# A change to a kernel

A Trainium2 kernel in raw Bass. Each change is traced through the code before it is run; then its result is given, and at the end why.

## The inputs

From the reference program:

~~~python
D_MODEL = 1024
BATCH = 1
SEQ = 1024
DEPTH = 1
MLSTM_HEADS = 4
MLSTM_HEAD_DIM = 256
MLSTM_WIDTH = MLSTM_HEADS * MLSTM_HEAD_DIM
MLSTM_CHUNK = 64
CONV_WIDTH = 4
ATTN_GROUPS = ((128, 1), (512, 4), (2048, 16))
N_GROUPS = len(ATTN_GROUPS)
HEADS_PER_GROUP = 4
ATTN_HEAD_DIM = 128
ATTN_HEADS = N_GROUPS * HEADS_PER_GROUP
ATTN_QKV_WIDTH = ATTN_HEADS * ATTN_HEAD_DIM
ATTN_OUT_WIDTH = HEADS_PER_GROUP * ATTN_HEAD_DIM
ROPE_DIM = ATTN_HEAD_DIM // 4
ROPE_THETA = 500000.0
EPS = 1e-6
IN_SPLITS = (MLSTM_WIDTH, MLSTM_WIDTH, MLSTM_WIDTH, MLSTM_WIDTH, MLSTM_HEADS, MLSTM_HEADS,
             ATTN_QKV_WIDTH, ATTN_QKV_WIDTH, ATTN_QKV_WIDTH, ATTN_OUT_WIDTH, D_MODEL, D_MODEL)
IN_WIDTH = sum(IN_SPLITS)
kernel_name = 'hybrid_mlstm_dilated_attn_block'
_drawn_inputs = setup_inputs
def setup_inputs(seed: int = 0) -> dict:
    key = jax.random.key(seed)
    ks = jax.random.split(key, 20)
    f32 = jnp.float32
    def nrm(k, shape, s):
        return jax.random.normal(k, shape, f32) * s
    x = nrm(ks[0], (BATCH, SEQ, D_MODEL), 1.0)
    c = nrm(ks[1], (BATCH, D_MODEL), 1.0)
    positions = (jax.random.randint(ks[2], (BATCH, 1), 0, 1024) + jnp.arange(SEQ)[None, :]).astype(jnp.int32)
    w_ada = nrm(ks[3], (DEPTH, D_MODEL, 3 * D_MODEL), D_MODEL ** -0.5)
    b_ada = nrm(ks[4], (DEPTH, 3 * D_MODEL), 0.02)
    g_norm = 1.0 + nrm(ks[5], (DEPTH, D_MODEL), 0.02)
    w_in = nrm(ks[6], (DEPTH, D_MODEL, IN_WIDTH), D_MODEL ** -0.5)
    b_igate = nrm(ks[7], (DEPTH, MLSTM_HEADS), 0.1)
    b_fgate = 3.0 + 3.0 * jax.random.uniform(ks[8], (DEPTH, MLSTM_HEADS), f32)
    w_conv = nrm(ks[9], (DEPTH, CONV_WIDTH, MLSTM_WIDTH), CONV_WIDTH ** -0.5)
    b_conv = nrm(ks[10], (DEPTH, MLSTM_WIDTH), 0.02)
    w_q_mlstm = nrm(ks[11], (DEPTH, MLSTM_HEADS, MLSTM_HEAD_DIM, MLSTM_HEAD_DIM), MLSTM_HEAD_DIM ** -0.5)
    w_k_mlstm = nrm(ks[12], (DEPTH, MLSTM_HEADS, MLSTM_HEAD_DIM, MLSTM_HEAD_DIM), MLSTM_HEAD_DIM ** -0.5)
    g_mlstm_head = 1.0 + nrm(ks[13], (DEPTH, MLSTM_HEADS, MLSTM_HEAD_DIM), 0.02)
    skip_mlstm = 1.0 + nrm(ks[14], (DEPTH, MLSTM_WIDTH), 0.02)
    w_out_mlstm = nrm(ks[15], (DEPTH, MLSTM_WIDTH, D_MODEL), MLSTM_WIDTH ** -0.5)
    w_out_attn = nrm(ks[16], (DEPTH, ATTN_OUT_WIDTH, D_MODEL), ATTN_OUT_WIDTH ** -0.5)
    w_out = nrm(ks[17], (DEPTH, D_MODEL, D_MODEL), D_MODEL ** -0.5)
    g_final = 1.0 + nrm(ks[18], (D_MODEL,), 0.02)
    return {'x': x, 'c': c, 'positions': positions, 'w_ada': w_ada, 'b_ada': b_ada,
            'g_norm': g_norm, 'w_in': w_in, 'b_igate': b_igate, 'b_fgate': b_fgate,
            'w_conv': w_conv, 'b_conv': b_conv, 'w_q_mlstm': w_q_mlstm, 'w_k_mlstm': w_k_mlstm,
            'g_mlstm_head': g_mlstm_head, 'skip_mlstm': skip_mlstm, 'w_out_mlstm': w_out_mlstm,
            'w_out_attn': w_out_attn, 'w_out': w_out, 'g_final': g_final}
def setup_inputs(seed=0):
    import zlib
    import numpy as np
    out = dict(_drawn_inputs(seed))
    spreads = {}
    factors = {'g_norm': 3.55,
     'b_igate': 64.0,
     'b_conv': 5.349,
     'g_mlstm_head': 64.0,
     'skip_mlstm': 24.437,
     'g_final': 8.685}
    for name, (base, spread) in spreads.items():
        noise = np.random.default_rng([zlib.crc32(name.encode()), seed]).standard_normal(out[name].shape)
        drawn = base * np.exp(spread * noise) if base else spread * noise
        out[name] = __import__('jax').numpy.asarray(drawn.astype(out[name].dtype))
    for name, factor in factors.items():
        out[name] = (out[name] * factor).astype(out[name].dtype)
    return out
~~~

## The kernel

This version passes the check below. Parts that the changes do not touch are left out, as marked.

~~~python
from contextlib import ExitStack
import numpy as np
import concourse.bass as bass
from concourse import mybir
F32, F32R, I32 = mybir.dt.float32, mybir.dt.float32r, mybir.dt.int32
ACT, ALU, AX = mybir.ActivationFunctionType, mybir.AluOpType, mybir.AxisListType
P = 128
D = 1024
S = 1024
KT = D // P
HALF = 512
HEADS, DH = 4, 256
NCH = S // P
# ... lines 14 to 27 left out
NADA = 5
# ... lines 29 to 56 left out
def build(nc, a, out):
    with ExitStack() as top:
        def sem(name):
            return top.enter_context(nc.semaphore(name))
        def sb(name, shape, dt=F32, ctx=top):
            return ctx.enter_context(nc.sbuf_tensor(name, shape, dt))
        def dram(name, shape):
            return nc.dram_tensor(name, shape, F32, kind="Internal").ap()
        ps = top.enter_context(nc.psum_tensor("banks", [P, 8, HALF], F32))
        acc_d = dram("gate_products", [P, D])
# ... lines 67 to 74 left out
        ident = sb("ident", [P, P])
        zero = sb("zero", [P, 1])
# ... lines 77 to 80 left out
        with ExitStack() as ctx:
            raw_lo = sb("raw_lo", [P, KT, D], F32, ctx)
# ... lines 83 to 116 left out
        stages = [setup(nc, a, sem, ps, locals()), mix(nc, a, sem, ps, locals()), merge(nc, a, sem, ps, locals()), finish(nc, a, out, sem, ps, locals())]
        block = top.enter_context(nc.Block())
        @block.sync
        def _(sp):
# ... lines 121 to 123 left out
        def _(pool):
# ... lines 125 to 127 left out
        def _(pe):
# ... lines 129 to 131 left out
        def _(act):
# ... lines 133 to 135 left out
        def _(dve):
# ... lines 137 to 140 left out
RING = [("wraw", [P, 2, D], F32), ("whi", [P, 2, D], F32R), ("wlo", [P, 2, D], F32R)]
SETTING = [
    ("s_wada", [P, NADA, D], F32),
# ... lines 144 to 146 left out
    ("s_x2_hi", [P, D], F32R), ("s_x2_lo", [P, D], F32R),
    ("s_xnT", [P, KT, S], F32), ("s_crow", [P, 3, D], F32), ("s_sq", [P, D], F32),
# ... lines 149 to 154 left out
MIXING = [
# ... lines 156 to 162 left out
    ("sm", [P, 2, 2, 2 * P], F32), ("pT", [P, 2, 2, P], F32), ("nm", [P, 2, 2], F32), ("acc", [P, D], F32), ("part", [P, HALF], F32),
# ... lines 164 to 167 left out
    ("cc", [P, 2, KT], F32),
]
FINISHING = [
    ("m_hi", [P, 2, KT, P], F32R), ("m_lo", [P, 2, KT, P], F32R),
    ("gate", [P, D], F32), ("gf", [P, D], F32),
    ("bg", [P, D], F32), ("ones", [P, P], F32), ("x_rows", [P, 2, D], F32), ("y", [P, 2, D], F32), ("yg", [P, 2, D], F32),
    ("junk", [P, D], F32), ("row_stats", [P, 2, 7], F32),
]
def setup(nc, a, sem, ps, T):
    ident, zero, one, band, diag = T["ident"], T["zero"], T["one"], T["band"], T["diag"]
    h_hi, h_lo, x_raw = T["h_hi"], T["h_lo"], T["raw_lo"]
    m = T["mixing"]
    rc, gb, mprev, halfpi, cc = (m[n] for n in ("rc", "gb", "mprev", "halfpi", "cc"))
    starts = T["gating"]["g_starts"]
    wraw, whi, wlo = (T["ring"][n] for n in ("wraw", "whi", "wlo"))
    tile_in, w_in, w_split, pool_s, proj = (T[n] for n in ("tile_in", "w_in", "w_split", "pool_s", "proj"))
    small_in, pos_in, g_ready, x2_split = (T[n] for n in ("small_in", "pos_in", "g_ready", "x2_split"))
    wada, gw_raw, gw_hi, gw_lo, gn, bc, ms, xs, _, x2_hi, x2_lo, xnT, crow, sq = T["setting"].values()
    c_in, gw_in = sem("c_in"), sem("gw_in")
    ada_in = [sem(f"ada_in{j}") for j in range(NADA)]
    ada_used, gw_split, consts, setup_s = sem("ada_used"), sem("gw_split"), T["consts"], sem("pool_setup")
    c_sig, c_silu, x_warm, x_sq, x_var, x_root, x_norm, x_turned, x_kept = \
        (sem(n) for n in ("c_sig", "c_silu", "x_warm", "x_sq", "x_var", "x_root", "x_norm", "x_turned", "x_kept"))
    ms_ready, h_full, h_high, h_low, x2_high, dve_s = (sem(n) for n in ("ms_ready", "h_full", "h_high", "h_low", "x2_high", "dve_setup"))
# ... lines 192 to 198 stand in the diff
            sp.dma_start(x_raw[:, t, :], a["x"][t * P:(t + 1) * P, :]).then_inc(tile_in[t], 16)
        for j in range(2 * KT):
            if j == 2:
                T["first_weights"](sp, 1)
                sp.dma_start(gw_raw[:], a["w_gates"].rearrange("p (k c) -> p k c", k=KT)).then_inc(gw_in, 16)
# ... lines 204 to 210 stand in the diff
        nc.gpsimd.memset(zero[:], 0.0).then_inc(setup_s, 1)
        nc.gpsimd.memset(ident[:], 0.0).then_inc(setup_s, 1)
        nc.gpsimd.memset(band[:], 0.0).then_inc(setup_s, 1)
        nc.gpsimd.memset(diag[:], 0.0).then_inc(setup_s, 1)
        nc.gpsimd.memset(halfpi[:], PI / 2).then_inc(setup_s, 1)
        nc.gpsimd.memset(starts[:], 1.0).then_inc(setup_s, 1)
        nc.gpsimd.memset(mprev[:], 0.0).then_inc(setup_s, 1)
        pool.wait_ge(setup_s, 7)
        nc.gpsimd.affine_select(out=ident[:], in_=ident[:], compare_op=ALU.not_equal, fill=1.0, base=0,
                                pattern=[[-1, P]], channel_multiplier=1).then_inc(consts, 1)
# ... lines 221 to 226 left out
        nc.gpsimd.memset(starts[:, 0::P], 0.0).then_inc(consts, 1)
        nc.gpsimd.memset(one[:], 1.0).then_inc(consts, 1)
        pool.wait_ge(consts, 6)
        nc.gpsimd.memset(diag[64:128, 0:64], NEG).then_inc(consts, 1)
        pool.wait_ge(consts, 7)
        pool.sem_inc(w_split, 2)
        def weights(q):
            pool.wait_ge(w_in[q], 16)
            nc.gpsimd.tensor_tensor(whi[:, q, :], wraw[:, q, :], zero[:].broadcast_to([P, D]), ALU.add).then_inc(pool_s, 1)
# ... lines 236 to 246 stand in the diff
        for b in range(2):
            act.sem_inc(T["kept"][b], 1)
        A = nc.scalar.activation
        act.dma_start(gn[:], a["g_cols"]).then_inc(small_in, 16)
        act.dma_start(bc[:], a["b_cols"]).then_inc(small_in, 16)
# ... lines 252 to 258 stand in the diff
            A(xs[:, 2, 4 * b:4 * b + 4], xs[:, 1, 4 * b:4 * b + 4], ACT.Abs_reciprocal_sqrt).then_inc(x_root, 1)
        def square(t):
            act.wait_ge(tile_in[t], 16)
            if t > BY_ACT[0]:
# ... lines 263 to 269 stand in the diff
        def high(k, part):
            act.wait_ge(ms_ready, k + 1)
            A(h_hi[:, k, part], xnT[:, k, part], ACT.Identity, scale=ms[:, 0, k:k + 1], bias=ms[:, 1, k:k + 1]).then_inc(h_high, 1)
        act.wait_ge(consts, 7)
# ... lines 274 to 293 stand in the diff
            A(xnT[:, k, :], xnT[:, k, :], ACT.Identity, scale=ms[:, 0, k:k + 1], bias=ms[:, 1, k:k + 1]).then_inc(h_full, 1)
        act.wait_ge(w_in[0], 32)
        A(x2_hi[:], wraw[:, 0, :], ACT.Copy).then_inc(x2_high, 1)
    def vector(dve):
        step = Steps(dve, dve_s)
# ... lines 299 to 306 stand in the diff
            var, r, w = xs[:, 1, part], xs[:, 2, part], xs[:, 4, part]
            dve.wait_ge(x_sq, sum(t < 4 * b + 4 for t in BY_ACT))
            v.tensor_scalar(var, xs[:, 0, part], 1.0 / D, EPS, ALU.mult, ALU.add).then_inc(x_var, 1)
            dve.wait_ge(x_root, b + 1)
            for out in (xs[:, 3, part], xs[:, 5, part]):
                step(v.scalar_tensor_tensor(w, r, -0.5, r, ALU.mult, ALU.mult))
                step(v.tensor_tensor(w, w, var, ALU.mult))
                step(v.scalar_tensor_tensor(out, w, 1.5, r, ALU.add, ALU.mult))
# ... lines 315 to 326 stand in the diff
            dve.wait_ge(ada_used, 2 * k + 2)
            v.scalar_tensor_tensor(ms[:, 0, k:k + 1], ms[:, 2, k:k + 1], 1.0, gn[:, k:k + 1], ALU.add, ALU.mult).then_inc(ms_ready, 1)
        def square(t):
            dve.wait_ge(tile_in[t], 16)
            step(v.tensor_tensor_reduce(crow[:, 2, :], x_raw[:, t, :], x_raw[:, t, :], 1.0, 0.0, ALU.mult, ALU.add, xs[:, 0, t:t + 1]))
        for b in range(2):
            for t in BY_DVE:
# ... lines 334 to 342 stand in the diff
            dve.wait_ge(h_full, k + 1)
            v.tensor_tensor(h_lo[:, k, :], xnT[:, k, :], h_hi[:, k, :].bitcast(F32), ALU.subtract).then_inc(h_low, 1)
        dve.wait_ge(x2_high, 1)
        v.tensor_tensor(x2_lo[:], wraw[:, 0, :], x2_hi[:].bitcast(F32), ALU.subtract).then_inc(x2_split, 1)
    def tensor(pe):
        t_ = nc.tensor
# ... lines 349 to 365 stand in the diff
            for d in range(KT):
                mm = t_.transpose(ps[:, turn_bank(t) + d // 4, (d % 4) * P:(d % 4 + 1) * P], x_raw[:, t, d * P:(d + 1) * P],
                                  ident[:])
            mm.then_inc(x_turned, 1)
        for k in range(KT):
            cols = slice(k * P, (k + 1) * P)
            parts = ((whi[:, 0, cols], wlo[:, 0, cols], ps[:, 0:2, :]), (whi[:, 1, cols], wlo[:, 1, cols], ps[:, 6:8, :]),
                     (gw_hi[:, k, :], gw_lo[:, k, :], ps[0:64, 4:6, :]))
            def by_high(j, h):
                w_hi, w_lo, to = parts[j]
                hi = h_hi[:, k, h * HALF:(h + 1) * HALF]
                t_.matmul(to[:, h, :], w_hi, hi, start=(k == 0), stop=False)
                t_.matmul(to[:, h, :], w_lo, hi, start=False, stop=False)
            if k == 0:
# ... lines 380 to 388 stand in the diff
                        by_high(j, h)
            else:
                pe.wait_ge(h_high, k + 2)
                for j in range(3):
                    for h in range(2):
                        by_high(j, h)
            pe.wait_ge(h_low, k + 1)
            for j, (w_hi, w_lo, to) in enumerate(parts):
                for h in range(2):
                    mm = t_.matmul(to[:, h, :], w_hi, h_lo[:, k, h * HALF:(h + 1) * HALF], start=False, stop=(k == KT - 1))
                    if k == KT - 1:
                        mm.then_inc(g_ready if j == 2 else proj, 1)
    return {"sync": sync, "gpsimd": gpsimd, "tensor": tensor, "scalar": scalar, "vector": vector}
def three_pass(t_, out, w_hi, w_lo, x_hi, x_lo, first, last):
    t_.matmul(out, w_hi, x_hi, start=first, stop=False)
    t_.matmul(out, w_hi, x_lo, start=False, stop=False)
    return t_.matmul(out, w_lo, x_hi, start=False, stop=last)
def mix(nc, a, sem, ps, T):
    ident, zero, band, diag, h_hi, h_lo = (T[n] for n in ("ident", "zero", "band", "diag", "h_hi", "h_lo"))
# ... lines 408 to 411 left out
    v1, og, hc, gr, dec, turn, cv, sg, xc, fold, sw, kw, cst, hin, hnb, small, vr, sm, pT, nm, acc, part, num0, ew, qm, vt, szb, st, ct, cw, \
        hpa, cosT, sinT, rc, gb, mprev, wlast, halfpi, cc = T["mixing"].values()
# ... lines 414 to 420 left out
    M0, M1, M2, A0, A1, A2 = (ps[:, b, :] for b in range(2, 8))
# ... lines 422 to 452 left out
    def sync(sp):
# ... lines 454 to 456 left out
        def turn_gates():
# ... lines 458 to 463 left out
            sp.dma_start(dec[:].rearrange("p h c -> p (h c)"),
                         wi_d.rearrange("(o h) c -> o (h c)", o=1).broadcast_to([P, HEADS * NCH])).then_inc(dec_in, 16)
        def load_gate(j):
            if j:
                sp.wait_ge(acc_used, j)
            sp.dma_start(part[:], a["w_ada_gate"][j // 2 * P:(j // 2 + 1) * P, j % 2 * HALF:(j % 2 + 1) * HALF]).then_inc(acc_in, 16)
# ... lines 470 to 479 left out
        def spread_weights(i):
            sp.wait_ge(coef_out, i * 16 + 16)
            for g in range(GROUPS):
                if g == 2:
                    sp.wait_ge(pv_kept, i * 12 + 13)
                sp.dma_start(cb[g], coef_d[g:g + 1, :].broadcast_to([P, S])).then_inc(cb_in[g], 16)
# ... lines 486 to 491 left out
        for i in range(HEADS):
            for p in range(CHUNKS):
# ... lines 494 to 500 left out
                if p == (3 if i else 5):
                    sp.dma_start(ew_flat, r1_d[i:i + 1, :].broadcast_to([P, S])).then_inc(e_in, 16)
# ... lines 503 to 524 left out
    def tensor(pe):
        t_ = nc.tensor
        for i in range(0, HEADS):
            def project(n, h):
                pe.wait_ge(w_split, chunk(i, n) + 3)
                pe.wait_ge(kept[h], i * MAIN + n + 1)
                for k in range(KT):
                    mm = three_pass(t_, ps[:, h, :], whi[:, n % 2, k * P:(k + 1) * P], wlo[:, n % 2, k * P:(k + 1) * P],
                                    h_hi[:, k, h * HALF:(h + 1) * HALF], h_lo[:, k, h * HALF:(h + 1) * HALF],
                                    k == 0, k == KT - 1)
                mm.then_inc(proj, 1)
# ... lines 536 to 538 left out
            def project_tokens(n, h):
# ... lines 540 to 555 left out
                for c in range(4 * h, 4 * h + 4):
                    to = ps[:, TOKEN_BANKS[n // 2 * 2][c // 2], (c % 2) * DH:(c % 2 + 1) * DH]
                    for j in range(KT // 2):
                        k = n % 2 * (KT // 2) + j
                        w = slice(j * DH, (j + 1) * DH)
                        mm = three_pass(t_, to, h_hi[:, k, c * P:(c + 1) * P], h_lo[:, k, c * P:(c + 1) * P],
                                        w_hi[:, w], w_lo[:, w], j == 0, j == KT // 2 - 1)
                mm.then_inc(proj, 1)
            def fold_weights():
# ... lines 565 to 568 left out
                for d in range(2):
                    for e in range(2):
                        cols = slice(d * P, (d + 1) * P)
                        mm = three_pass(t_, A1[:, d * DH:(d + 1) * DH], w_hi[:, 0, e, cols], w_lo[:, 0, e, cols],
                                        w_hi[:, 1, e, :], w_lo[:, 1, e, :], e == 0, e == 1)
                mm.then_inc(proj, 2)
            def head_q():
# ... lines 576 to 579 left out
                for j in range(4):
                    pe.wait_ge(qk_kept, i * 4 + j + 1)
                    e, h = j // 2, j % 2
                    for d in range(2):
                        tok = slice(h * HALF, (h + 1) * HALF)
                        mm = three_pass(t_, (M0, M1)[h], fold[:, 0, d, e * P:(e + 1) * P], fold[:, 1, d, e * P:(e + 1) * P],
                                        xc_hi[:, d, tok], xc_lo[:, d, tok], d == 0, d == 1)
                    mm.then_inc(qk_out, 1)
            def scores_and_keys(c):
# ... lines 589 to 594 left out
                for d in range(2):
                    mm = t_.transpose(M0[:, P + d * P:P + (d + 1) * P], xc[:, d, cs], ident[:])
                mm.then_inc(sk_out, 1)
            def numerator(c):
# ... lines 599 to 603 left out
                mm = t_.matmul(M1[:, 0:DH + 1], sw[:, c % 2, :], v1[:, c, 0:DH + 1], start=True, stop=True)
                for d in range(2) if c else ():
                    mm = t_.matmul(M2[:, 0:DH + 1], qm[:, d, c * P:(c + 1) * P], cst[:, d, :], start=(d == 0), stop=(d == 1))
                mm.then_inc(num_out, 1)
            def state_update(c):
                pe.wait_ge(num_kept, i * 8 + c + 2)
                for d in range(2):
                    mm = t_.matmul((M1, M2)[d][:, 0:DH + 1], kw[:, c % 2, d * P:(d + 1) * P], v1[:, c, 0:DH + 1],
                                   start=True, stop=True)
                mm.then_inc(upd_out, 1)
            def turn_output():
                pe.wait_ge(normed, i + 2)
                for j in range(4):
                    if j == 3:
                        pe.wait_ge(out_used, i * 4 + 5)
                    for c in range(4):
                        mm = t_.transpose((M0, M1, M2, M0)[j][:, c * P:(c + 1) * P],
                                          og[:, 4 * (j % 2) + c, (j // 2) * P:(j // 2 + 1) * P], ident[:])
                    mm.then_inc(out_turned, 1)
            def turn_values(g):
# ... lines 624 to 626 left out
                for j in range(2):
                    for c in range(4):
                        k = 4 * j + c
                        mm = t_.transpose((A1, A2)[j][:, c * P:(c + 1) * P], tn[g % 2][:, k * P:(k + 1) * P], ident[:])
                    mm.then_inc(v_turned, 1)
            def attend(g, x):
                if x == 0:
                    turn_values(g)
                if x < 4:
                    pe.wait_ge(roped, i * 6 + 2 * g + 2)
                    pe.wait_ge(masked, i * 24 + 8 * g + 2 * x + 1)
                    for u in range(2):
                        t, b = 2 * x + u, blocks(g, 2 * x + u)
                        mm = t_.matmul(A0[:, u * 2 * P:u * 2 * P + b * P], qa[:, g % 2, 0, t * P:(t + 1) * P],
                                       qa[:, g % 2, 1, (t + 1 - b) * P:(t + 1) * P], start=True, stop=True)
                    mm.then_inc(score_out, 1)
                if x >= 2:
# ... lines 644 to 646 left out
                    for u in range(2):
                        t, b = 2 * (x - 2) + u, blocks(g, 2 * (x - 2) + u)
                        for j in range(b):
                            mm = t_.matmul(A2[:, u * P:(u + 1) * P], vt[:, t + 1 - b + j, :], pT[:, u, j, :],
                                           start=(j == 0), stop=(j == b - 1))
                    mm.then_inc(pv_out, 1)
                if 1 <= x <= 4:
# ... lines 654 to 656 left out
                    for u in range(2):
                        for j in range(blocks(g, 2 * (x - 1) + u)):
                            mm = t_.transpose(A1[:, (2 * u + j) * P:(2 * u + j + 1) * P],
                                              sm[:, (x - 1) % 2, u, j * P:(j + 1) * P], ident[:])
                    mm.then_inc(p_turned, 1)
            for n in range(2 if i == 0 else 0, MAIN):
# ... lines 663 to 667 left out
                if n == 6 and i == 0:
                    pe.wait_ge(gr_in, 16)
                    t_.transpose(M2[:, 0:P], gr[:], ident[:]).then_inc(hc_turned, 1)
# ... lines 671 to 686 left out
    def scalar(act):
        A = nc.scalar.activation
        act.sem_inc(qk_kept, 2)
        act.sem_inc(pv_kept, 1)
        for i in range(0, HEADS):
# ... lines 692 to 720 left out
            def weights_high(q, to, free):
                act.wait_ge(proj, free)
                act.wait_ge(w_in[q % 2], (q // 2 + 1) * 16)
                A(whi[:, to, :], wraw[:, q % 2, :], ACT.Copy).then_inc(w_high, 1)
# ... lines 725 to 730 left out
            def gate_rows():
                act.wait_ge(gate_read, 1)
                act.wait_ge(small_in, 64)
                A(rows[:, 2, :], ps[32:32 + HEADS, 4:6, :], ACT.Abs, bias=gb[32:32 + HEADS, 1:2]).then_inc(gate_abs, 1)
                A(rows[:, 0, :], ps[0:HEADS, 4:6, :], ACT.Identity, bias=gb[0:HEADS, 0:1]).then_inc(gate_abs, 1)
# ... lines 736 to 747 left out
            def o_sigmoid(h):
                act.wait_ge(summed, i * 4 + h + 3)
                part = og[:, 4 * h:4 * h + 4, :]
                A(part, part, ACT.Sigmoid).then_inc(o_sig, 1)
            def z_sigmoid(n):
# ... lines 753 to 756 left out
                A((tn[1], tn[0], tn[1])[n - ZA], (cv[:], sg[:], szb)[n - ZA], ACT.Sigmoid).then_inc(z_sig, 1)
            def conv_sigmoid(q):
# ... lines 759 to 761 left out
                A(sg[:], cv[:], ACT.Sigmoid).then_inc(conv_sig, 1)
            def xc_high(q):
                act.wait_ge(xc_done, i * 2 + q + 1)
                A(xc_hi[:, q, :], xc[:, q, :], ACT.Copy).then_inc(xc_high_done, 1)
            def fold_high():
                act.wait_ge(proj, fold_done(i))
                A(fold[:, 0].rearrange("p d e -> p (d e)"), A1, ACT.Copy, scale=KSCALE).then_inc(fold_split, 1)
            def head_keep():
                act.wait_ge(ua_done, i + 1)
                for j in range(4):
                    e, h = j // 2, j % 2
                    act.wait_ge(qk_out, i * 4 + j + 1)
                    A(qm[:, e, h * HALF:(h + 1) * HALF], (M0, M1)[h], ACT.Copy).then_inc(qk_kept, 1)
            def head_decays():
                act.wait_ge(hc_turned, 1)
                turned = M2[:, 0:P].rearrange("p (h q c) -> p h q c", h=HEADS, q=4)
                A(hc[:, :, 0, :], turned[:, :, 0, :], ACT.Copy).then_inc(hc_done, 1)
# ... lines 779 to 787 left out
            def inter(c):
# ... lines 789 to 792 left out
                if c:
                    A(hin[:], M2[:, 0:DH + 1], ACT.Copy, scale=hc[:, i, 1, c:c + 1]).then_inc(inter_kept, 1)
# ... lines 795 to 801 left out
            def attend(g, x):
                if x >= 2:
# ... lines 804 to 807 left out
                    A(num[g][:, 2 * P * s:2 * P * (s + 1)], A2[:, 0:2 * P], ACT.Copy).then_inc(pv_kept, 1)
# ... lines 809 to 878 left out
    def vector(dve):
# ... lines 880 to 883 left out
        v.tensor_scalar(row(3), ps[32:32 + HEADS, 4:6, :], gb[32:32 + HEADS, 1:2], 0.0, ALU.add, ALU.min).then_inc(gate_read, 1)
# ... lines 885 to 919 left out
        def gate_part(j):
            k, to = j // 2, acc[:, j % 2 * HALF:(j % 2 + 1) * HALF]
            dve.wait_ge(acc_in, 16 * (j + 1))
            if k:
                dve.wait_ge(acc_used, j - 1)
                v.scalar_tensor_tensor(to, part[:], cc[:, 1, k:k + 1], to, ALU.mult, ALU.add).then_inc(acc_used, 1)
            else:
                v.tensor_scalar(to, part[:], cc[:, 1, 0:1], None, ALU.mult).then_inc(acc_used, 1)
        step = Steps(dve, dve_s)
        for i in range(0, HEADS):
# ... lines 930 to 955 left out
            def intra_args():
                dve.wait_ge(e_in, (i + 1) * 16)
                v.tensor_tensor(ew[:], ew[:], band[:, 0:P].unsqueeze(1).broadcast_to([P, NCH, P]), ALU.add).then_inc(e_arg, 1)
            def add_half(n, h):
                dve.wait_ge(kept[h], i * MAIN + n + 2)
                part = (v1, og)[n // OA][:, 4 * h:4 * h + 4, 0:DH]
                v.tensor_tensor(part, part, tn[h].rearrange("p (c e) -> p c e", e=DH), ALU.add).then_inc(summed, 1)
            def rope(n):
# ... lines 964 to 974 left out
                v.tensor_tensor(x, x, rot, ALU.add).then_inc(roped, 1)
# ... lines 976 to 982 left out
            def head_out(c):
                if c == 0:
                    dve.wait_ge(o_sig, i * 2 + 2)
                if c:
                    dve.wait_ge(inter_kept, i * 7 + c)
                    dve.wait_ge(gated, i * 8 + c)
                    v.tensor_tensor(hnb[:], M1[:, 0:DH + 1], hin[:], ALU.add).then_inc(num_kept, 1)
# ... lines 990 to 999 left out
            def state(c):
                dve.wait_ge(upd_out, i * 7 + c + 1)
                for d in range(2):
                    v.scalar_tensor_tensor(cst[:, d, :], cst[:, d, :], dec[:, i, c:c + 1], (M1, M2)[d][:, 0:DH + 1],
                                           ALU.mult, ALU.add).then_inc(state_done, 1)
            def head_norm():
                dve.wait_ge(squares, i * 8 + 8)
                v.tensor_scalar(vr[:, 1, :], vr[:, 0, :], 1.0 / DH, EPS, ALU.mult, ALU.add).then_inc(var_done, 1)
# ... lines 1008 to 1014 left out
                v.tensor_tensor(og[:], og[:], vr[:, 5, :].unsqueeze(2).broadcast_to([P, NCH, DH]), ALU.mult).then_inc(normed, 1)
            def head_scaled():
                for j in range(4):
# ... lines 1018 to 1020 left out
                    v.scalar_tensor_tensor(part, (M0, M1, M2, M0)[j], hp[:, q, 6:7], part, ALU.mult, ALU.add).then_inc(out_used, 1)
# ... lines 1022 to 1031 left out
            def attend(g, x):
# ... lines 1033 to 1036 left out
                if x < 4:
                    dve.wait_ge(score_out, i * 12 + 4 * g + x + 1)
                    v.tensor_copy(small[:, 3:4], zero[:])
                    for u in range(2):
                        t, b = 2 * x + u, blocks(g, 2 * x + u)
                        mask = diag[:] if g == 2 else band[:, (2 - b) * P:2 * P]
                        v.tensor_tensor_reduce(sm[:, x % 2, u, 0:b * P], A0[:, u * 2 * P:u * 2 * P + b * P], mask, SCALE, -3e38,
                                               ALU.add, ALU.max, st[:, g, t, 0:1]).then_inc(masked, 1)
# ... lines 1045 to 1056 left out
            def weigh_groups():
# ... lines 1058 to 1062 left out
                v.tensor_tensor(ex, mx, top.unsqueeze(1).broadcast_to([P, GROUPS, NCH]), ALU.subtract).then_inc(ct_arg, 1)
# ... lines 1064 to 1068 left out
                v.tensor_tensor(wt, ex, cw[:, 3, 2, :].unsqueeze(1).broadcast_to([P, GROUPS, NCH]), ALU.mult).then_inc(cw_done, 1)
# ... lines 1070 to 1141 left out
def merge(nc, a, sem, ps, T):
    h_hi, h_lo, um_d, ua_d, mg_d, zero = (T[n] for n in ("h_hi", "h_lo", "um_d", "ua_d", "mg_d", "zero"))
# ... lines 1144 to 1183 left out
    def gpsimd(pool):
        def split(l, at):
# ... lines 1186 to 1188 left out
            nc.gpsimd.tensor_tensor(whi[:, l % 2, 0:n], raw[:, l % 2, 0:n], zero[:].broadcast_to([P, n]), ALU.add).then_inc(pool_s, 1)
# ... lines 1190 to 1199 left out
    def tensor(pe):
        def product(l, at, j, bank_free, k0, kn, x_hi, x_lo, x_done=None):
            pe.wait_ge(w_split, at + (SPLIT0 + 1))
            for h in range(2):
                bank_free(h)
                for k in range(kn):
                    if x_done is not None and h == 0:
                        pe.wait_ge(x_done, k0 + k + 1)
                    mm = three_pass(nc.tensor, ps[:, 2 * j + h, :], whi[:, l % 2, k * P:(k + 1) * P], wlo[:, l % 2, k * P:(k + 1) * P],
                                    x_hi[:, k0 + k, h * HALF:(h + 1) * HALF], x_lo[:, k0 + k, h * HALF:(h + 1) * HALF],
                                    k == 0, k == kn - 1)
                mm.then_inc(proj, 1)
# ... lines 1212 to 1239 left out
    def scalar(act):
        A = nc.scalar.activation
        def sigmoids(m, b, j, at):
            for h in range(2):
                act.wait_ge(proj, 2 * at + (PROJ0 + h + 1))
                A(qa[:, b, j, h * HALF:(h + 1) * HALF], ps[:, 2 * j + h, :], ACT.Sigmoid).then_inc(sig_done, 1)
        def split_high(ks):
            for k in ks:
# ... lines 1248 to 1250 left out
                A(b_hi[:, k, :], b_raw[:, k, :], ACT.Copy).then_inc(b_hi_done, 1)
# ... lines 1252 to 1261 left out
        for k in range(KT):
# ... lines 1263 to 1266 left out
            A(h_hi[:, k, :], raw_lo[:, k, :], ACT.Copy).then_inc(w_hi_done, 1)
        act.wait_ge(merged_half, 4 * KT + 4)
        act.dma_start(mg_d[KT - 1], mg[:]).then_inc(mg_out, 16)
    def vector(dve):
        v = nc.vector
        def merge_tile(m, b, at):
            for h in range(2):
# ... lines 1274 to 1279 left out
                v.tensor_tensor(mg[:, tok], sa, ps[:, 4 + h, :], ALU.mult).then_inc(dve_s, 1)
                v.tensor_tensor(sc, sc, ps[:, 6 + h, :], ALU.mult).then_inc(merged_half, 1)
                dve.wait_ge(dve_s, 2 * m + (h + 1))
                dve.wait_ge(merged_half, 4 * m + (2 * h + 5))
                v.tensor_tensor(mg[:, tok], mg[:, tok], sc, ALU.add).then_inc(merged_half, 1)
# ... lines 1285 to 1301 left out
def finish(nc, a, out, sem, ps, T):
    mg_d, acc_d, w_hi, w_lo, zero = (T[n] for n in ("mg_d", "acc_d", "h_hi", "h_lo", "zero"))
# ... lines 1304 to 1317 left out
    def sync(sp):
# ... lines 1319 to 1323 left out
        sp.dma_start(bg[:], a["b_gate"].broadcast_to([P, D])).then_inc(row_in, 16)
        sp.dma_start(gf[:], a["g_final"].broadcast_to([P, D])).then_inc(row_in, 16)
        for t in range(0, NCH // 2):
            for b in range(2):
                rows = slice((t * 2 + b) * P, (t * 2 + b + 1) * P)
                sp.wait_ge(y_left, t * 2 + b + 1)
                sp.dma_start(out[rows, 0:HALF], y[:, b, 0:HALF]).then_inc(y_out[b], 16)
                sp.wait_ge(y_right, t * 2 + b + 1)
                sp.dma_start(out[rows, HALF:], y[:, b, HALF:]).then_inc(y_out[b], 16)
        for b in range(2):
            sp.wait_ge(y_out[b], 32 * (NCH // 2) + 32)
    def gpsimd(pool):
# ... lines 1336 to 1347 left out
        split(0, slice(0, KT - 1), mr[:, 0, 0:KT - 1], 1).then_inc(m_part, 1)
        pool.wait_ge(merged_half, 4 * KT + 2)
        split(0, slice(KT - 1, KT), mg[:, 0:P].unsqueeze(1), 2).then_inc(m_split, 1)
        pool.wait_ge(m_in[1], 16)
        split(1, slice(0, KT - 1), mr[:, 1, 0:KT - 1], 3).then_inc(m_part, 1)
        split(1, slice(KT - 1, KT), mg[:, P:2 * P].unsqueeze(1), 4).then_inc(m_split, 1)
        pool.wait_ge(mg_out, 16 * KT + 16)
        pool.wait_ge(m_part, 2)
        for t in range(1, NCH // 2):
            for b in range(2):
# ... lines 1358 to 1361 left out
                split(b, slice(0, KT), mr[:, b], t * 2 + (b + 3)).then_inc(m_split, 1)
    def tensor(pe):
# ... lines 1364 to 1366 left out
        for h in range(2):
            mm = nc.tensor.matmul(ps[:, 2 + h, :], ones[:], gate[:, h * HALF:(h + 1) * HALF], start=True, stop=True)
        mm.then_inc(gate_out, 1)
        for t in range(0, NCH // 2):
            for b in range(2):
# ... lines 1372 to 1375 left out
                for h in range(2):
                    for k in range(KT):
                        if b == 0 and h == 0:
                            pe.wait_ge(w_lo_done, k + 1)
                        cols = slice(h * HALF, (h + 1) * HALF)
                        mm = three_pass(nc.tensor, ps[:, 2 * b + h, :], m_hi[:, b, k, :], m_lo[:, b, k, :], w_hi[:, k, cols],
                                        w_lo[:, k, cols], k == 0, k == KT - 1)
                    mm.then_inc(prod, 1)
    def scalar(act):
        A = nc.scalar.activation
        act.wait_ge(proj, BRANCH_DONE + 2)
        for t in range(0, NCH // 2):
            for b in range(2):
                act.wait_ge(added, t * 4 + 2 * b + 2)
                act.dma_start(xt[:, b, :], a["x"][bass.ds((t * 2 + b) * P, P), :]).then_inc(x_in[b], 16)
                for h in range(2):
                    act.wait_ge(added, t * 4 + 2 * b + h + 5)
                    A(junk[:, h * HALF:(h + 1) * HALF], y[:, b, h * HALF:(h + 1) * HALF], ACT.Square,
# ... lines 1394 to 1398 left out
                A(y[:, b, 0:HALF], yg[:, b, 0:HALF], ACT.Copy, scale=sc[:, b, 5:6]).then_inc(y_left, 1)
    def vector(dve):
# ... lines 1401 to 1403 left out
        v.tensor_tensor(gate[:], bg[:], ps[:, 2:4, :].rearrange("p h c -> p (h c)"), ALU.add).then_inc(gate_kept, 1)
        dve.wait_ge(gate_kept, 1)
        for t in range(0, NCH // 2):
            step = Steps(dve, dve_s, t, PER)
            for b in range(2):
                for h in range(2):
                    cols = slice(h * HALF, (h + 1) * HALF)
# ... lines 1411 to 1413 left out
                    step(v.tensor_tensor(y[:, b, cols], gate[:, cols], ps[:, 2 * b + h, :], ALU.mult))
                    if h == 0:
                        dve.wait_ge(x_in[b], (t + 1) * 16)
                    v.tensor_tensor(y[:, b, cols], y[:, b, cols], xt[:, b, cols], ALU.add).then_inc(added, 1)
# ... lines 1418 to 1422 left out
                step(v.tensor_tensor(sc[:, b, 4:5], sc[:, b, 0:1], sc[:, b, 6:7], ALU.add))
                v.tensor_scalar(sc[:, b, 1:2], sc[:, b, 4:5], 1.0 / D, EPS, ALU.mult, ALU.add).then_inc(var_done, 1)
# ... lines 1425 to 1427 left out
                step(v.tensor_scalar(w, w, -0.5, 1.5, ALU.mult, ALU.add))
                step(v.tensor_tensor(r2, r, w, ALU.mult))
                step(v.scalar_tensor_tensor(w, r2, sc[:, b, 1:2], r2, ALU.mult, ALU.mult))
                step(v.tensor_scalar(w, w, -0.5, 1.5, ALU.mult, ALU.add))
                v.tensor_tensor(sc[:, b, 5:6], r2, w, ALU.mult).then_inc(scale_done, 1)
                dve.wait_ge(scale_done, t * 2 + b + 1)
                v.tensor_scalar(y[:, b, HALF:], yg[:, b, HALF:], sc[:, b, 5:6], None, ALU.mult).then_inc(y_right, 1)
            step.end()
    return {"sync": sync, "gpsimd": gpsimd, "tensor": tensor, "scalar": scalar, "vector": vector}
def kernel(**inputs):
    import concourse.bacc as bacc
    from concourse.bass_utils import run_bass_kernel_spmd
    x = {k: np.asarray(v) for k, v in inputs.items()}
    w_in = x["w_in"][0]
    def tiles(w):
        return np.ascontiguousarray(w.reshape(-1, P, w.shape[1]).transpose(1, 0, 2)).reshape(P, -1)
# ... lines 1444 to 1448 left out
    main = np.empty((HEADS, CHUNKS, P, D), np.float32)
    for i in range(HEADS):
# ... lines 1451 to 1454 left out
        for n, c in zip((*range(VA), *range(QKV, MAIN)), starts):
            main[i, chunk(i, n) - i * CHUNKS] = tiles(w_in[:, c:c + P])
        for n, c in ((VA, mw + DH * i), (OA, 2 * mw + DH * i)):
            for h in range(2):
                main[i, chunk(i, n + h) - i * CHUNKS] = tiles(w_in[h * D // 2:(h + 1) * D // 2, c:c + DH])
    gates = np.zeros((D, 64), np.float32)
    gates[:, 0:HEADS] = w_in[:, gate0:gate0 + HEADS]
    gates[:, 32:32 + HEADS] = w_in[:, gate0 + HEADS:gate0 + 2 * HEADS]
    gate_bias = np.zeros((P, 2), np.float32)
# ... lines 1464 to 1466 left out
    merging = np.zeros((4 * KT, P, D), np.float32)
    for m in range(KT):
        c = slice(m * P, (m + 1) * P)
        merging[gates_at(m)] = tiles(w_in[:, ga0:ga0 + D][:, c])
        merging[gates_at(m) + 1] = tiles(w_in[:, ga0 + D:ga0 + 2 * D][:, c])
        merging[branches_at(m)] = tiles(x["w_out_mlstm"][0][:, c])
        merging[branches_at(m) + 1, :, 0:HEADS * P] = tiles(x["w_out_attn"][0][:, c])
    hp = np.zeros((P, HEADS, 2, 8), np.float32)
    per = lambda w: w.reshape(HEADS, 2, P).transpose(2, 0, 1)
    for j in range(4):
        hp[..., j] = per(x["w_conv"][0, j])
    hp[..., 4], hp[..., 5], hp[..., 6] = per(x["b_conv"][0]), per(x["skip_mlstm"][0]), per(x["g_mlstm_head"][0])
    wqk = np.stack([x["w_q_mlstm"][0], x["w_k_mlstm"][0]], 1).transpose(0, 1, 3, 2)
    pairs = wqk.reshape(HEADS, 2, 2, P, DH).transpose(0, 3, 1, 2, 4).reshape(HEADS, P, D)
    for i in range(HEADS):
        main[i, fold_chunk(i) - i * CHUNKS] = pairs[i]
    half = ROPE // 2
    freq = THETA ** (-np.arange(half, dtype=np.float32) / half)
    rope = np.stack([np.tile(freq, 2), np.repeat([-1.0, 1.0], half)], 1).astype(np.float32)
# ... lines 1486 to 1491 stand in the diff
        "gate_bias": gate_bias, "rope_const": rope, "w_gates": tiles(gates), "w_all": np.concatenate([main.reshape(-1, P, D), merging]), "head_params": hp,
        "w_out": x["w_out"][0], "g_final": x["g_final"].reshape(1, D),
    }
    nc = bacc.Bacc("TRN2", target_bir_lowering=False, num_devices=1)
    feed, aps = {}, {}
    for k, v in arrays.items():
        feed["in_" + k] = np.ascontiguousarray(v)
        aps[k] = nc.dram_tensor("in_" + k, v.shape, mybir.dt.from_np(v.dtype), kind="ExternalInput").ap()
    out = nc.dram_tensor("out_rows", (S, D), F32, kind="ExternalOutput").ap()
    build(nc, aps, out)
    r = run_bass_kernel_spmd(nc, [feed], core_ids=[0])
    return r.results[0]["out_rows"].reshape(1, S, D)
~~~

## The check

Each version is built for the chip and then run in the instruction-level simulator with its race detector on. The run must end, and the outputs must be finite and agree with the reference within bounds. A version can fail by a data race, a semaphore race, a deadlock, NaN or inf, wrong values, a read of memory that it has not written, or a refusal by the build. The simulator fills memory that was never written with NaN and refuses most reads of bytes that still belong to an earlier tile. The race detector takes semaphore waits and drains, with what follows from them, as order. Queue order serves between TensorE's matmuls and transposes, except in the row-tile case below; on another engine it does not order a compute instruction's write after an earlier compute instruction's read, whatever the distance. It also counts as data races, when nothing orders them, two engines on one PSUM bank and 32-partition quadrant, reads included; two matmuls from different row tiles of one tiling mode into one bank and quadrant; and two Pool instructions in which different Q7 cores both read or both write the same 16 partitions, the cores being counted from each operand's start partition. A wait on an engine's compute instruction covers its earlier compute instructions. Most reads of SBUF or PSUM bytes last written under another tensor's name are refused, padding included.

## Change 1, to the kernel above

~~~diff
--- before.py
+++ after.py
@@ -192,7 +192,7 @@
     def turn_bank(t):
         return 2 + 2 * (t % 3)
     def sync(sp):
-        sp.dma_start(crow[:, 0, :], a["c_row"].broadcast_to([P, D])).then_inc(c_in, 16)
+        sp.dma_start(crow[0:1, 0, :], a["c_row"]).then_inc(c_in, 16)
         sp.dma_start(cc[:, 0, :], a["c_cols"]).then_inc(c_in, 16)
         T["first_weights"](sp, 0)
         for t in range(NCH):
@@ -204,7 +204,7 @@
                 sp.dma_start(m["hpa"][:], a["head_params"]).then_inc(T["hp_in"], 16)
             if j >= NADA:
                 sp.wait_ge(ada_used, j - NADA + 1)
-            sp.dma_start(wada[:, j % NADA, :], a["w_ada_cols"][j]).then_inc(ada_in[j % NADA], 16)
+            sp.dma_start(wada[:, j % NADA, :], a["w_ada_first"][j] if j < 2 else a["w_ada_cols"][j]).then_inc(ada_in[j % NADA], 16)
             if j in (6, 8):
                 T["first_weights"](sp, j // 2 - 1)
     def gpsimd(pool):
@@ -236,11 +236,9 @@
             pool.wait_ge(pool_s, q + 1)
             nc.gpsimd.tensor_tensor(wlo[:, q, :], wraw[:, q, :], whi[:, q, :].bitcast(F32), ALU.subtract).then_inc(w_split, 1)
         weights(0)
-        pool.wait_ge(x_norm, NCH)
+        pool.wait_ge(ms_ready, 1)
         pool.wait_ge(pool_s, 2)
         nc.gpsimd.tensor_tensor(wlo[:, 1, :], wraw[:, 1, :], whi[:, 1, :].bitcast(F32), ALU.subtract).then_inc(w_split, 1)
-        pool.wait_ge(gw_in, 16)
-        nc.gpsimd.tensor_tensor(gw_hi[:], gw_raw[:], zero[:].unsqueeze(2).broadcast_to([P, KT, 64]), ALU.add).then_inc(gw_split, 1)
         pool.wait_ge(gw_split, 1)
         nc.gpsimd.tensor_tensor(gw_lo[:], gw_raw[:], gw_hi[:].bitcast(F32), ALU.subtract).then_inc(gw_split, 1)
     def scalar(act):
@@ -252,7 +250,7 @@
         act.dma_start(gb[:], a["gate_bias"]).then_inc(small_in, 16)
         act.dma_start(rc[:], a["rope_const"]).then_inc(small_in, 16)
         act.wait_ge(c_in, 32)
-        A(crow[:, 1, :], crow[:, 0, :], ACT.Sigmoid).then_inc(c_sig, 1)
+        A(crow[0:1, 1, :], crow[0:1, 0, :], ACT.Sigmoid).then_inc(c_sig, 1)
         A(cc[:, 1, :], cc[:, 0, :], ACT.Sigmoid).then_inc(c_sig, 1)
         def root(b):
             act.wait_ge(x_var, b + 1)
@@ -263,7 +261,7 @@
                 act.wait_ge(x_sq, t - BY_ACT[0])
             A(sq[:], x_raw[:, t, :], ACT.Square, accum_out=xs[:, 0, t:t + 1]).then_inc(x_sq, 1)
         def keep_turned(t):
-            act.wait_ge(x_turned, t + 1)
+            act.wait_ge(x_turned, t + 1 + (2 if t >= NCH // 2 else 0))
             for h in range(2):
                 A(xnT[:, 4 * h:4 * h + 4, t * P:(t + 1) * P], ps[:, turn_bank(t) + h, :].rearrange("p (k c) -> p k c", k=4),
                   ACT.Copy).then_inc(x_kept, 1)
@@ -274,20 +272,26 @@
         A(xs[:, 2, 7:8], one[:], ACT.Abs_reciprocal_sqrt).then_inc(x_warm, 1)
         act.wait_ge(x_warm, 1)
         act.dma_start(m["szb"][0:ROPE, :].bitcast(I32), a["positions"].partition_broadcast(ROPE)).then_inc(pos_in, 16)
+        act.wait_ge(c_silu, 4)
+        A(crow[:, 1, :], ps[:, 0:2, :].rearrange("p b c -> p (b c)"), ACT.Copy).then_inc(c_silu, 1)
         for t in BY_ACT:
             square(t)
             if t == NCH // 2 - 1:
                 root(0)
         for t in range(NCH):
-            if t == NCH // 2 - 1:
+            if t == NCH // 2 - 2:
                 root(1)
             if t == NCH // 2:
                 act.wait_ge(w_split, 3)
                 act.wait_ge(w_in[1], 16)
                 A(whi[:, 1, :], wraw[:, 1, :], ACT.Copy).then_inc(pool_s, 1)
+                act.wait_ge(gw_in, 16)
+                A(gw_hi[:], gw_raw[:], ACT.Copy).then_inc(gw_split, 1)
             keep_turned(t)
+            if t == NCH // 2:
+                act.wait_ge(x_kept, NCH)
+                high(0, slice(0, HALF))
         act.wait_ge(x_kept, 2 * NCH)
-        high(0, slice(0, HALF))
         for k in range(KT):
             high(k, slice(0, S) if k else slice(HALF, S))
             act.wait_ge(h_high, k + 2)
@@ -299,8 +303,9 @@
         v = nc.vector
         for s, n in ((T["ua_done"], 1), (T["out_used"], 4), (T["masked"], 1)):
             dve.sem_inc(s, n)
+        v.memset(xnT[0:1, 0, 0:P], 1.0).then_inc(c_silu, 1)
         dve.wait_ge(c_sig, 2)
-        v.tensor_tensor(crow[:, 1, :], crow[:, 0, :], crow[:, 1, :], ALU.mult).then_inc(c_silu, 1)
+        v.tensor_tensor(crow[0:1, 1, :], crow[0:1, 0, :], crow[0:1, 1, :], ALU.mult).then_inc(c_silu, 1)
         v.tensor_tensor(cc[:, 1, :], cc[:, 0, :], cc[:, 1, :], ALU.mult).then_inc(c_silu, 1)
         def normalise(b):
             part = slice(4 * b, 4 * b + 4)
@@ -315,12 +320,17 @@
                 r = out
             for t in range(4 * b, 4 * b + 4):
                 v.tensor_scalar(x_raw[:, t, :], x_raw[:, t, :], xs[:, 5, t:t + 1], None, ALU.mult).then_inc(x_norm, 1)
+        def first_modulation():
+            for j in (2, 1):
+                dve.wait_ge(x_turned, NCH // 2 + 3 - j)
+                v.tensor_tensor(ms[:, j, 0:1], ps[:, 1, 2 - j:3 - j], bc[:, (j - 1) * KT:(j - 1) * KT + 1], ALU.add).then_inc(ada_used, 1)
+            dve.wait_ge(ada_used, 2)
+            v.scalar_tensor_tensor(ms[:, 0, 0:1], ms[:, 2, 0:1], 1.0, gn[:, 0:1], ALU.add, ALU.mult).then_inc(ms_ready, 1)
         def modulation(k):
             for j in (2, 1):
                 n = 2 * k + 2 - j
                 dve.wait_ge(ada_in[n % NADA], 16 * (n // NADA + 1))
-                if n:
-                    dve.wait_ge(ada_used, n)
+                dve.wait_ge(ada_used, n)
                 v.tensor_tensor_reduce(crow[:, 2, :], wada[:, n % NADA, :], crow[:, 1, :], 1.0,
                                        bc[:, (j - 1) * KT + k:(j - 1) * KT + k + 1], ALU.mult, ALU.add, ms[:, j, k:k + 1])\
                     .then_inc(ada_used, 1)
@@ -334,9 +344,9 @@
                 if t // 4 == b:
                     square(t)
             normalise(b)
-        dve.wait_ge(c_silu, 2)
         dve.wait_ge(small_in, 64)
-        modulation(0)
+        first_modulation()
+        dve.wait_ge(c_silu, 5)
         for k in range(KT):
             if k + 1 < KT:
                 modulation(k + 1)
@@ -349,17 +359,31 @@
         def keep_busy(n):
             for _ in range(n):
                 t_.transpose(ps[:, 0, 0:P], ident[:], ident[:])
+        def keep_first_busy(n):
+            for _ in range(n):
+                t_.transpose(ps[:, 3, 0:P], ident[:], ident[:])
         pe.sem_inc(proj, 4)
         pe.wait_ge(consts, 1)
         keep_busy(8)
+        pe.wait_ge(c_silu, 3)
+        for h in range(2):
+            mm = t_.matmul(ps[:, h, :], xnT[0:1, 0, 0:P], crow[0:1, 1, h * HALF:(h + 1) * HALF], start=True, stop=True)
+        mm.then_inc(c_silu, 1)
         for t in range(NCH // 2):
             pe.wait_ge(tile_in[t], 16)
+            if t == 0:
+                pe.wait_ge(c_silu, 5)
             keep_busy(8)
         for t in range(NCH):
             if t == NCH // 2:
                 for late in range(NCH // 2, NCH):
                     pe.wait_ge(tile_in[late], 16)
                     keep_busy(4)
+                for n in range(2):
+                    pe.wait_ge(ada_in[n], 16)
+                    for j in range(KT):
+                        mm = t_.matmul(ps[:, 1, n:n + 1], wada[:, n, j * P:(j + 1) * P], cc[:, 1, j:j + 1], start=(j == 0), stop=(j == KT - 1))
+                    mm.then_inc(x_turned, 1)
             pe.wait_ge(x_norm, t + 1)
             if t >= 3:
                 pe.wait_ge(x_kept, 2 * t - 4)
@@ -380,9 +404,11 @@
                 pe.wait_ge(w_split, 3)
                 pe.wait_ge(h_high, 1)
                 by_high(0, 0)
+                for t in range(5, NCH):
+                    pe.wait_ge(x_kept, 2 * t + 2)
+                    keep_first_busy(6)
                 pe.wait_ge(h_high, 2)
                 by_high(0, 1)
-                pe.wait_ge(x_kept, 2 * NCH)
                 for j in (1, 2):
                     pe.wait_ge(*((w_split, 4), (gw_split, 2))[j - 1])
                     for h in range(2):
@@ -1486,6 +1512,7 @@
     arrays = {
         "x": x["x"][0], "c_cols": np.ascontiguousarray(x["c"].reshape(KT, P).T), "positions": x["positions"].astype(np.int32),
         "c_row": x["c"],
+        "w_ada_first": np.stack([tiles(x["w_ada"][0, :, j * D:j * D + P]) for j in (1, 0)]),
         "w_ada_cols": np.stack([x["w_ada"][0, :, j * D + k * P:j * D + (k + 1) * P].T for k in range(KT) for j in (1, 0)]),
         "w_ada_gate": x["w_ada"][0, :, 2 * D:], "b_cols": np.ascontiguousarray(x["b_ada"][0, :2 * D].reshape(2 * KT, P).T), "b_gate": np.ascontiguousarray(x["b_ada"][:, 2 * D:]),
         "g_cols": np.ascontiguousarray(x["g_norm"].reshape(KT, P).T),
~~~

### Trace

1. The hunks, in order.
 - `sync` loads `crow[0:1, 0, :]` instead of all partitions; `wada` slots 0 and 1 take `w_ada_first`.
 - Pool waits on `ms_ready` 1 rather than `x_norm` 8, and loses the `gw_hi` write with its `gw_in` wait.
 - ACT: sigmoid on one row; `keep_turned` adds 2 for t >= 4; a copy of PSUM banks 0 and 1 into `crow[:, 1, :]`; `root(1)` at t = 2; `gw_hi` and the first `high` at t = 4.
 - DVE: memset of `xnT[0:1, 0, 0:P]`, one-row multiply, `first_modulation` reading bank 1, and a wait on `c_silu` 5.
 - PE: K = 1 broadcast into banks 0 and 1; products into bank 1 columns 0 and 1 with `x_turned` increments; `keep_first_busy` into bank 3; the wait on `x_kept` 16 is removed.
 - Host: `w_ada_first`.

2. Broadcast of the c row: does `c_silu` count properly? DVE's memset gives 1, and the two multiplies give 2 and 3, the multiplies behind `c_sig` 2. PE waits for 3, multiplies a [1,128] row of ones by `crow[0:1, 1, ...]`, and the second matmul gives 4. ACT waits for 4, copies `ps[:, 0:2, :]`, and gives 5. Each threshold names every earlier increment, so no alternative set can satisfy a wait. The next `keep_busy(8)` into bank 0 at t = 0 follows `pe.wait_ge(c_silu, 5)`, which closes bank 0. The ACT write of `crow` follows PE's read through 4.

3. Are those operands legal and written? Both matmul inputs are F32 on partition 0, each output is 512 fp32 columns in one bank, and ACT may read PSUM. Bytes of `xnT` come from the memset, those of `crow` from DMA, sigmoid and multiply. The later ACT writes to `xnT` follow `act.wait_ge(c_silu, 4)`. This closes.

4. Arithmetic of the first modulation. `tiles` puts row j*128+p, column c at [p, j*128+c]; `cc[p, 1, j]` holds silu of c[j*128+p]. The output on partition c is therefore the right sum over 1024 rows. Host order (1, 0) gives slot 0 the scale at columns D onward, and slot 1 the shift. DVE's j = 2 reads PSUM column 0 and `bc` column 8; j = 1 reads column 1 and `bc` column 0. `ms[:, 0, 0:1]` is (scale + 1) * gn. The values agree.

5. Does slot 1's start flag harm column 0? The Trainium skill's page "PSUM — Partial Sum Buffer" says a first matmul clears bits, not data. The group of column 0 is complete by then, so its sum stays.

6. Who orders DVE's read of bank 1? `x_turned` is 4 after tiles 0 to 3. The product n = 0 makes it 5, n = 1 makes it 6. For j = 2, DVE waits NCH // 2 + 3 - 2 = 5 and reads `ps[:, 1, 0:1]`. PE goes on to n = 1 after only `pe.wait_ge(ada_in[n], 16)`, writing `ps[:, 1, 1:2]` on all four quadrants. Does another DVE wait cover n = 1? `x_root` 2 comes from `root(1)` at t = 2, after ACT has kept tiles 0 and 1, hence only `x_turned` 2. `small_in` and `x_sq` do not name PE's products either. Value 5 does not include n = 1. The same PSUM page states that disjoint columns of one bank and quadrant still collide. This is an unordered pair of engines on bank 1.

7. `keep_turned` thresholds: tile 4 is the seventh increment, and t + 1 + 2 is 7; tile 7 needs 10. These match. PE's wait on `x_kept` before tile t is 2t - 4: tile 6 waits for 8, so tiles 0 to 3 are kept.

8. Bank 3 in `keep_first_busy`. PE has issued all eight tiles' transposes before the k loop. `turn_bank(6)` is 2 + 2 * (6 % 3) = 2, so tile 6 occupies banks 2 and 3; tile 7 occupies 4 and 5; tile 5 has 6 and 7. Could PE enter bank 3 before ACT has copied tile 6? The loop's first trip has t = 5 and waits for `x_kept` 12.

9. ACT adds two per tile, so 12 means tiles 0 to 5 are kept. Tile 6 brings 13 and 14. PE then issues six transposes of `ident` into `ps[:, 3, 0:P]`. ACT's h = 1 copy of `keep_turned(6)` reads all of bank 3, including those 128 columns. Nothing holds PE until 14; that wait belongs to the next trip, t = 6. `by_high(0, 0)` before the loop needs `h_high` 1, which ACT gives already after tile 4, so it supplies no later order. These are the same bytes, not merely the same bank: identity values can replace feature group 4 of tile 6. The last trip, t = 7, waits for 16 and is safe; the middle trip, t = 6, waits for 14 and is safe.

10. Bank 0 in the early `by_high(0, 0)`: it is outside the turn banks and its former readers are closed by `c_silu` 5. Its h_hi half is written by `high(0, slice(0, HALF))`, after `x_kept` 8, which covers the first 512 tokens. `by_high(0, 1)` writes bank 1 after `h_high` 2, itself behind `ms_ready`; DVE's bank 1 reads are finished. For banks 4 to 7, `h_high` 2 follows ACT's wait on `x_kept` 16, so the removed PE wait is covered.

11. Slots and the Pool. SP refills `wada` slot 0 after `ada_used` 1, which follows PE's product through `x_turned` 5; slot 1 follows 2 and 6. ACT writes `gw_hi` after `gw_in` 16 and gives `gw_split` 1, and Pool then gives 2. ACT's wait on `w_split` 3 needs only Pool's initial 2 and `weights(0)`. Pool's later wait on `ms_ready` needs DVE, which needs PE's `x_turned` 6 and not Pool's second split. No cycle appears.

12. Ranking: the bank 3 overwrite of step 9 and the bank 1 conflict of step 6 both lack an ordering wait on every schedule. The bank 1 pair comes earlier in the program. The overwrite might also change values, but the access conflict itself is what the race detector counts. The forecast is a data race, with both places supporting it.

Verdict before the run: it fails with a data race (chance of passing: 4 in 100).

### Result

The version failed with a data race.

~~~text
PsumBankConflict: PSUM bank conflict (core 0): DVE READ(banks) and the earlier PE WRITE(banks) both use PSUM bank 1, partitions 0-31, and nothing orders them: the earlier instruction is PE instruction #106 and engine DVE is only synchronized with PE instructions through #98.
Prior Instruction I-1055 :  PE Matmult out=[dt.float32@banks_set+513:[[4096, 128], [1, 1]]] in=[dt.float32@cc_set+15:[[16, 128], [1, 1]], dt.float32@s_wada_set+1920:[[5120, 128], [1, 128]]] start_tensor_calc=False stop_tensor_calc=True tile_size=(128, 128) tile_position=(0, 0)  update:S[x_turned]++1
Current Instruction I-10825 : DVE TensorTensor wait:S[x_turned]>=5 out=[dt.float32@s_ms_set+16:[[24, 128], [1, 1]]] in=[dt.float32@banks_set+512:[[4096, 128], [1, 1]], dt.float32@s_bc_set+8:[[16, 128], [1, 1]]] op=AluOpType.add  update:S[ada_used]++1
~~~

## Trying a fix

Step 6 found it: DVE I-10825, waiting on `x_turned` 5, reads bank 1 column 0 against PE #106 writing column 1 (`banks_set+513`); DVE knows PE only through #98. The repair needs count 6. Step 9's bank 3 overwrite moves to free bank 1.

~~~diff
--- before.py
+++ after.py
@@ -323,5 +323,5 @@
         def first_modulation():
             for j in (2, 1):
-                dve.wait_ge(x_turned, NCH // 2 + 3 - j)
+                dve.wait_ge(x_turned, NCH // 2 + 2)
                 v.tensor_tensor(ms[:, j, 0:1], ps[:, 1, 2 - j:3 - j], bc[:, (j - 1) * KT:(j - 1) * KT + 1], ALU.add).then_inc(ada_used, 1)
             dve.wait_ge(ada_used, 2)
@@ -362,5 +362,5 @@
         def keep_first_busy(n):
             for _ in range(n):
-                t_.transpose(ps[:, 3, 0:P], ident[:], ident[:])
+                t_.transpose(ps[:, 1, 0:P], ident[:], ident[:])
         pe.sem_inc(proj, 4)
         pe.wait_ge(consts, 1)
~~~

Count 6 is tile transposes 4 plus both products, so both DVE reads follow PE's writes; PE needs nothing from `first_modulation` before then. `keep_first_busy` enters bank 1 after `h_high` 1, behind `ms_ready` and those reads; `by_high(0, 1)` then starts bank 1 afresh, in PE order. Bank 3 is left to tile 6. No semaphore total changes. The remaining risk is a fault in left-out lines that the early stop hid. Chance of passing: 88 in 100.

The patched version passed the check.

The run confirms that the two edits together pass; neither was tested alone, and the patched version was not run on a chip. Waiting for 6 cures the reported pair. It gives up the overlap of DVE's scale read with PE's shift group. Moving the filler to bank 1 leaves bank 3 to tile 6 and keeps the trips' waits; that hunk's need rests on the code, since no run named bank 3. No further place to mend shows in the printed lines.

## Why change 1 failed

The check, like the Trainium skill's page "PSUM — Partial Sum Buffer", counts bank and 32-partition quadrant, so disjoint columns give no protection. Before the change, DVE formed the first modulation from `wada` and `crow` in SBUF, and no filler wrote a turn bank.

On a chip the values could be wrong. That page says such a collision raises an error and can return wrong data, though no run shows whether these accesses would overlap in time.

The trace in hindsight. The forecast was right for the reported fault. Steps 6 and 9 hold, and step 6 decided the result.

Neither finding rested on left-out lines.

To carry over. When a change lets PE put two separately signalled results into one PSUM bank and 32-partition quadrant, check that every read there by another engine is ordered against each group, not just the group that made its column: either the read waits for the later group, or PE waits for the read before it starts that group. When filler transposes target a bank, check that its last reader is finished at the first trip's wait.
